# A change to a kernel

A Trainium2 kernel in raw Bass. Each change is traced through the code before it is run; then its result is given, and at the end why.

## The inputs

From the reference program:

~~~python
D_MODEL = 1024
BATCH = 1
SEQ = 512
DEPTH = 1
MEM_LEN = 256
HG_HEADS = 4
HG_DK = 128
HG_DV = 128
HG_WIDTH = HG_HEADS * HG_DV
HG_CHUNK = 64
SG_GROUPS = 4
SG_DIM = 128
SG_WIDTH = SG_GROUPS * SG_DIM
SG_CHUNK = 128
MIX_WIDTH = HG_WIDTH + SG_WIDTH
IN_WIDTH = 4 * HG_WIDTH + 2 * SG_WIDTH
X_HEADS = 4
X_HEAD_DIM = D_MODEL // X_HEADS
D_FF = 2816
ALPHA = (2.0 * DEPTH) ** 0.25
BETA = (8.0 * DEPTH) ** -0.25
LN_EPS = 1e-5
GRID_W = 64
CTX_LEN = 256
D_BRANCH = D_MODEL // 2
NA_HEAD_DIM = 64
NA_HEADS = D_BRANCH // NA_HEAD_DIM
WIN_ROWS = 8
WIN_COLS = 16
Q_COLS = 16
BAND_COLS = min(Q_COLS + WIN_COLS, GRID_W)
SHORT_CONV_W = 3
CONF_CONV_W = 31
N_BRANCH = 3
EPS = 1e-6
NEG_INF = -1e30
A_Q = 0 * D_BRANCH
A_K = 1 * D_BRANCH
A_V = 2 * D_BRANCH
A_Z = 3 * D_BRANCH
B_B = 4 * D_BRANCH
B_C = 5 * D_BRANCH
B_V = 6 * D_BRANCH
B_Z = 7 * D_BRANCH
C_GLU = 8 * D_BRANCH
C_Z = 10 * D_BRANCH
GATES = 11 * D_BRANCH
D_IN = GATES + N_BRANCH * D_MODEL
_drawn_inputs = setup_inputs
def setup_inputs(seed=0):
    out = dict(first_inputs(seed))
    for name, value in second_inputs(seed + 1).items():
        if name != "x":
            out[name + "_2"] = value
    return out
def setup_inputs(seed=0):
    import zlib
    import numpy as np
    out = dict(_drawn_inputs(seed))
    spreads = {}
    factors = {'ln1_b': 3.6,
     'hg_norm_g': 3.753,
     'sg_ln_g': 5.224,
     'sg_ln_b': 8.0,
     'sg_b_s': 3.923,
     'ln2_b': 4.285,
     'mem_ln_g': 8.0,
     'mem_ln_b': 8.0,
     'ln3_b': 4.113,
     'ln4_b': 4.294,
     'ctx_2': 3.162,
     'q_norm_g_2': 8.0,
     'k_norm_g_2': 8.0,
     'rpb_2': 41.192,
     'conv_conf_b_2': 8.0,
     'ln_conf_g_2': 6.695,
     'ln_conf_b_2': 26.2}
    for name, (base, spread) in spreads.items():
        noise = np.random.default_rng([zlib.crc32(name.encode()), seed]).standard_normal(out[name].shape)
        drawn = base * np.exp(spread * noise) if base else spread * noise
        out[name] = __import__('jax').numpy.asarray(drawn.astype(out[name].dtype))
    for name, factor in factors.items():
        out[name] = (out[name] * factor).astype(out[name].dtype)
    return out
~~~

## The kernel

This version passes the check below. Parts that the changes do not touch are left out, as marked.

~~~python
from contextlib import ExitStack
import concourse.bass as bass
import numpy as np
from concourse import mybir
F32 = mybir.dt.float32
F32R = mybir.dt.float32r
I32 = mybir.dt.int32
ACT = mybir.ActivationFunctionType
ALU = mybir.AluOpType
AX = mybir.AxisListType.X
P = 128
T = 512
D = 1024
KD = D // P
TB = T // P
F_FF = 2816
KF = F_FF // P
M = 256
# ... lines 19 to 21 left out
KW = W5 // P
ALPHA = 2.0 ** 0.25
# ... lines 24 to 27 left out
HD = 64
ROWS, GRID = 8, 64
QC, BAND = 16, 32
NCB = GRID // QC
# ... lines 32 to 39 left out
RING = 4
SB = 8
S_FFN1 = 0
S_DOWN1 = S_FFN1 + 2 * KF
DOWN_STRIPS = 3
# ... lines 45 to 49 left out
S_CTXK = S_XQ + KD
S_XO = S_CTXK + KW
S_CTXV = S_XO + KD
S_FFN2 = S_CTXV + KW
S_DOWN2 = S_FFN2 + 2 * KF
# ... lines 55 to 62 left out
G_DOWN1 = G_FFN1 + 2 * KF
G_MIX = G_DOWN1 + KD
G_WOUT = G_MIX + 24
G_MEMK = G_WOUT + KD
ADA_STRIPS = 24
# ... lines 68 to 70 left out
G_PV = G_CTXK + KW
UNITS = 2 * XH
G_XO = G_PV + UNITS
G_CTXV = G_XO + KD
G_FFN2 = G_CTXV + MB
G_DOWN2 = G_FFN2 + 2 * KF
# ... lines 77 to 88 left out
class Nth:
    def __init__(self, base, per=0, i=0):
        assert per % RING == 0
        self.base, self.per, self.i = base, per, i
        self.slot = base % RING
        self.turn = base // RING + (per // RING) * i if per else base // RING
        self.n = base + per * i if per else base
    def plus(self, k):
        return Nth(self.base + k, self.per, self.i)
def ge(eng, sem, value):
    if not (isinstance(value, int) and value <= 0):
        eng.wait_ge(sem, value)
class Chain:
    def __init__(self, eng, sem):
        self.eng, self.sem, self.n, self.extra = eng, sem, 0, 0
# ... lines 104 to 113 left out
def hybrid_blocks(nc, stream, ada_in, cond_in, x_in, mem_in, ctx_in, cols_in, const_in, mask_in, rows_in, wst_in, band_in, rpb_in,
                  out):
    with ExitStack() as ctx:
        def sem(name):
            return ctx.enter_context(nc.semaphore(name))
# ... lines 119 to 121 left out
        aux = ctx.enter_context(nc.psum_tensor("aux", [P, 4, T], F32))
# ... lines 123 to 126 left out
        with ExitStack() as ph:
            cond_row = sb("cond_row", [P, 2, D], F32, ph)
            ada_prod = sb("ada_prod", [P, 2, D], F32, ph)
        a_hi = sb("a_hi", [P, KD, T], F32R)
        a_lo = sb("a_lo", [P, KD, T], F32R)
# ... lines 132 to 136 left out
        mean_d = sb("mean_d", [P, P])
        mean_w = sb("mean_w", [P, P])
# ... lines 139 to 145 left out
        zsum, rstd = work[:, 0], work[:, 1]
        sq = sb("sq", [P, 2, T])
        ctxk = sb("ctxk", [P, KW, M])
        ctxv = sb("ctxv", [P, MB, W5])
        ada_w = [ctxk[:].rearrange("p c t -> p (c t)"), ctxv[:].rearrange("p c t -> p (c t)")]
        def col(name, c=0, n=1):
            at, _ = COLS[name]
            return cols[:, at + c:at + c + n]
        with ExitStack() as ph:
            hid_hi = sb("hid_hi", [P, KF, T], F32R, ph)
            hid_lo = sb("hid_lo", [P, KF, T], F32R, ph)
# ... lines 157 to 174 left out
        with ExitStack() as ph:
            side = sb("side", [P, KD, M], F32, ph)
            side_hi = sb("side_hi", [P, KD, M], F32R, ph)
            side_lo = sb("side_lo", [P, KD, M], F32R, ph)
# ... lines 179 to 218 left out
        strip_done = sem("strip_done")
        proj_read = [sem(f"proj_read{b}") for b in range(RING)]
        in_cols, in_const, in_mask, in_mem, in_ctx, in_band = (
            sem(n) for n in ("in_cols", "in_const", "in_mask", "in_mem", "in_ctx", "in_band"))
        in_x = [sem(f"in_x{n}") for n in range(4)]
        const_set = sem("const_set")
        dve_step, act_step = sem("dve_step"), sem("act_step")
        x_hi, x_lo = sem("x_hi"), sem("x_lo")
        in_cond, cond_silu = sem("in_cond"), sem("cond_silu")
        hid_h, hid_l = sem("hid_h"), sem("hid_l")
# ... lines 229 to 234 stand in the diff
        lb_max, lb_exp = sem("lb_max"), sem("lb_exp")
        m_sig, m_f, m_k, m_lf, m_b, m_fresh, m_zero = (
            sem(n) for n in ("m_sig", "m_f", "m_k", "m_lf", "m_b", "m_fresh", "m_zero"))
        l_diff, l_exp, l_fac, l_mm, l_put = (
            sem(n) for n in ("l_diff", "l_exp", "l_fac", "l_mm", "l_put"))
        i_diff, i_expd, i_expb, i_ke, i_qe, i_tr, i_ket, i_kv, i_state, i_o, i_copy, i_osq, i_ms, i_std, i_on = (
            sem(n) for n in ("i_diff", "i_expd", "i_expb", "i_ke", "i_qe", "i_tr", "i_ket", "i_kv", "i_state", "i_o",
# ... lines 242 to 257 left out
        LN_EXP = "natural_log_exp_and_others"
        def inverse_root(chain, dst, src, eps):
            chain.link(nc.scalar.activation(dst, src, ACT.Ln, bias=eps_c[:, eps:eps + 1]))
            return nc.scalar.activation(dst, dst, ACT.Exp, scale=-0.5)
        def result(eng, st, g):
            eng.wait_ge(strip_done, st.n + 1)
            return proj[:, g.slot]
        def split_hi(act, st):
            if isinstance(st.n, int) and st.n >= STRIPS:
                return
            act.wait_ge(raw_in[st.slot], 16 * st.turn + 16)
            ge(act, strip_done, st.n - (RING - 1))
            nc.scalar.activation(w_hi[:, st.slot], raw[:, st.slot], ACT.Copy).then_inc(hi_ready, 1)
        def split_lo(dve, st):
            if isinstance(st.n, int) and st.n >= STRIPS:
                return
            dve.wait_ge(hi_ready, st.n + 1)
            nc.vector.tensor_tensor(w_lo[:, st.slot], raw[:, st.slot], w_hi[:, st.slot].bitcast(F32),
                                    ALU.subtract).then_inc(lo_ready, 1)
        def product(dst, wh, wl, xh, xl, start, stop, moving_weights=False):
# ... lines 278 to 282 left out
        def feature_strip(pe, st, g, xh, xl, first=0, blocks=SB, last=True, order=None, ready=None, n=T, blk0=0):
            pe.wait_ge(lo_ready, st.n + 1)
            if first == 0:
                ge(pe, proj_read[g.slot], g.turn)
            for j, k in enumerate(order or range(blocks)):
                if ready:
                    ready(k)
                at = (blk0 + k) * P
                mm = product(proj[:, g.slot, :n], w_hi[:, st.slot, at:at + P], w_lo[:, st.slot, at:at + P],
                             xh[:, first + k], xl[:, first + k], first == 0 and j == 0, last and j == blocks - 1)
            mm.then_inc(strip_done, 1)
        def strip_pair(pe, st, g, xh, xl, ready, order=None):
# ... lines 295 to 305 left out
        def token_strip(pe, st, q, groups, xh, xl, ready=None):
            pe.wait_ge(lo_ready, st.n + 1)
            for kk in range(2):
# ... lines 309 to 311 left out
                for t, g in enumerate(groups):
                    if k == 0:
                        ge(pe, proj_read[g.slot], g.turn)
                    mm = product(proj[:, g.slot], w_hi[:, st.slot, kk * W5:(kk + 1) * W5],
                                 w_lo[:, st.slot, kk * W5:(kk + 1) * W5], xh[:, k, t * P:(t + 1) * P],
# ... lines 317 to 352 stand in the diff
                pe.wait_ge(zsum_step, m.z0 + 1 + m.chunks)
                nc.tensor.matmul(aux[:, 0, :m.n], m.mean[:], zsum[:, :m.n], start=True, stop=True).then_inc(n_mean, 1)
                return
            pe.wait_ge(zsum_step, m.z0 + m.chunks)
            nc.tensor.matmul(aux[:, 0], m.mean[:], zsum, start=True, stop=False)
            g = m.groups[-1]
            pe.wait_ge(proj_read[g.slot], g.turn + 1)
            nc.tensor.matmul(aux[:, 0], m.mean[:], h[:, KD - 1], start=False, stop=True).then_inc(n_mean, 1)
        def pe_stats(pe, m):
            if m.summed:
                pe.wait_ge(n_acc, m.a0 + m.chunks - 1)
# ... lines 364 to 372 stand in the diff
                nc.vector.tensor_tensor(m.src[:, c], m.src[:, c], aux[:, 0, :m.n], ALU.subtract).then_inc(n_cent, 1)
        def act_squares(act, m, ready=None, shift=None, lo=0, hi=None):
            if lo == 0:
                nc.scalar.preload_act_table_set(LN_EXP)
            for c in range(lo, hi or m.chunks):
                if m.ck is None:
                    ready(c)
                else:
                    act.wait_ge(n_cent, 8 * m.ck + c + 1)
                if c >= 2 and m.summed:
                    act.wait_ge(n_acc, m.a0 + max(1, c - 2))
                elif c >= 2:
                    act.wait_ge(n_stat, m.t0 + c - 1)
                nc.scalar.activation(sq[:, c % 2, :m.n], m.src[:, c], ACT.Square,
                                     bias=shift(c) if shift else 0.0).then_inc(n_sq, 1)
        def act_std(act, m, chain):
            act.wait_ge(n_stat, m.t0 + (1 if m.summed else m.chunks))
            inverse_root(chain, rstd[:, :m.n], aux[:, 1, :m.n], m.eps).then_inc(n_std, 1)
        def dve_normalise(dve, m, lo=0, hi=None, before=None):
            if lo == 0:
                dve.wait_ge(n_std, m.k + 1)
            for c in range(lo, m.chunks + 1 if hi is None else hi):
# ... lines 395 to 400 stand in the diff
                    dve.wait_ge(n_hi, m.h0 + c)
                    nc.vector.scalar_tensor_tensor(m.lo[:, c - 1], m.dst[:, c - 1], m.shift(c - 1),
                                                   m.hi[:, c - 1].bitcast(F32), ALU.add,
                                                   ALU.subtract).then_inc(n_lo, 1)
        def act_hi(act, m, lo=0, hi=None):
            for c in range(lo, m.chunks if hi is None else hi):
                act.wait_ge(n_xn, m.c0 + c + 1)
                nc.scalar.activation(m.hi[:, c], m.dst[:, c], ACT.Identity, bias=m.shift(c)).then_inc(n_hi, 1)
        def pool_shift(pool, m):
            for c in range(m.chunks):
# ... lines 411 to 421 stand in the diff
                                        sq[:, c % 2, :m.n], ALU.add).then_inc(n_acc, 1)
        def pool_sum(pool, m, ready):
            ge(pool, n_mean, m.ck)
            nc.gpsimd.memset(zsum[:, :m.n], 0.0).then_inc(zsum_step, 1)
            for c in range(m.chunks):
                ready(c)
                pool.wait_ge(zsum_step, m.z0 + 1 + c)
                nc.gpsimd.tensor_tensor(zsum[:, :m.n], zsum[:, :m.n], m.src[:, c], ALU.add).then_inc(zsum_step, 1)
        def pool_residual_sum(pool, m, beside=None):
            ge(pool, n_mean, m.ck)
            nc.gpsimd.memset(zsum, 0.0).then_inc(zsum_step, 1)
            for c in range(KD - 1):
                g = m.groups[c]
                pool.wait_ge(proj_read[g.slot], g.turn + 1)
                pool.wait_ge(zsum_step, m.z0 + 1 + c)
                nc.gpsimd.tensor_tensor(zsum, zsum, h[:, c], ALU.add).then_inc(zsum_step, 1)
                if c == 1 and beside:
# ... lines 439 to 462 stand in the diff
                    strip_pair(pe, Nth(s0), Nth(g0), a_hi, a_lo, ready)
                for j in range(2 if first and pair else 0, 4):
                    feature_strip(pe, Nth(s0 + j, 4, i), Nth(g0 + j, 4, i), a_hi, a_lo,
                                  ready=ready if first and j == 0 else None)
# ... lines 467 to 481 stand in the diff
                    st, g = Nth(s0 + j, 4, i), Nth(g0 + j, 4, i)
                    split_hi(act, st.plus(3))
                    if j % 2 == 0:
                        res = result(act, st, g)
                        if not first:
                            act.wait_ge(proj_read[g.plus(1).slot], g.plus(1).turn)
                        nc.scalar.activation(sq[:, j // 2], res, ACT.Silu).then_inc(proj_read[g.slot], 1)
                    else:
                        act.wait_ge(proj_read[g.slot], g.turn + 1)
                        hc = hid_hi[:, bass.ds(2 * i + j // 2, 1)].rearrange("p a t -> p (a t)") if not first \
# ... lines 492 to 496 left out
        def dve_ffn(dve, s0, g0, hid0):
            def two(i, first):
                for j in range(4):
                    st, g = Nth(s0 + j, 4, i), Nth(g0 + j, 4, i)
                    split_lo(dve, st.plus(3))
                    if j % 2:
                        gate_g = Nth(g0 + j - 1, 4, i)
                        res = result(dve, st, g)
                        dve.wait_ge(proj_read[gate_g.slot], gate_g.turn + 1)
                        nc.vector.tensor_tensor(work[:, j // 2], sq[:, j // 2], res,
                                                ALU.mult).then_inc(proj_read[g.slot], 1)
                        dve.wait_ge(hid_h, hid0 + j // 2 + 1 + 2 * i)
                        a, b = (x[:, bass.ds(2 * i + j // 2, 1)].rearrange("p a t -> p (a t)") if not first
                                else x[:, j // 2] for x in (hid_lo, hid_hi))
                        nc.vector.tensor_tensor(a, work[:, j // 2], b.bitcast(F32), ALU.subtract).then_inc(hid_l, 1)
# ... lines 512 to 529 stand in the diff
                dve.wait_ge(cond_silu, 1)
            for c in range(2):
# ... lines 532 to 546 stand in the diff
                [P, 3 * KD, 2]), ALU.add).then_inc(ada_out, 1)
        def act_only_splits(act, s0, lo, hi):
            for n in range(lo, hi):
                split_hi(act, Nth(s0 + n + 3))
        def dve_only_splits(dve, s0, lo, hi):
            for n in range(lo, hi):
                split_lo(dve, Nth(s0 + n + 3))
# ... lines 554 to 599 left out
        def dve_put(dve, lev):
# ... lines 601 to 603 left out
            if lev < LEVELS - 1:
# ... lines 605 to 607 left out
                for b in range(2):
                    part = slice(HB * b, HB * (b + 1))
                    dst = score[part, :, :, part].rearrange("p c h (b two n) -> p (c h) b two n", two=2,
# ... lines 611 to 654 left out
        def pe_mix(pe):
            for i in range(24):
                st = Nth(S_MIX + i)
                if 8 <= i < 16:
                    g0 = G_MIX + (i // 4) * 4
# ... lines 660 to 709 left out
        def act_mix(act, chain):
# ... lines 711 to 717 left out
            for i in range(24):
                st, g = Nth(S_MIX + i), Nth(G_MIX + i)
                split_hi(act, st.plus(3))
                if i < 4:
                    res = result(act, st, g)
# ... lines 723 to 727 left out
                if 4 <= i < 8:
                    res = result(act, st, g)
# ... lines 730 to 751 left out
                if 16 <= i < 20:
                    res = result(act, st, g)
# ... lines 754 to 770 left out
                if i >= 20:
                    res = result(act, st, g)
# ... lines 773 to 778 left out
        def dve_mix(dve, chain):
# ... lines 780 to 784 left out
            def gating(gg):
# ... lines 786 to 788 left out
                dst = aux[:, gg].rearrange("p (c t) -> p c t", c=TB)
# ... lines 790 to 793 left out
            for i in range(24):
# ... lines 795 to 833 left out
                if i == 16:
                    for t in range(TB):
                        dve.wait_ge(proj_read[Nth(G_MIX + 12 + t).slot], Nth(G_MIX + 12 + t).turn + 1)
                        for gg in range(HH):
                            last = nc.vector.bn_stats(bnst[:, 4 * t + gg], sv[:, t, gg * P:(gg + 1) * P])
# ... lines 839 to 876 left out
            gating(3)
            mix_lo_of(6)
            mix_lo_of(7)
            split_lo(dve, Nth(S_WOUT + 3))
        def pool_mix(pool):
# ... lines 882 to 888 stand in the diff
            for dst, src in ((levmask[:].rearrange("p l t -> p (l t)"), mask_in[:, 0:LEVELS * 64]),
                             (idmask[:], mask_in[:, LEVELS * 64:]),
                             (wst[:].rearrange("p g t -> p (g t)"), wst_in),
                             (rows[:].rearrange("p a t -> p (a t)"), rows_in.partition_broadcast(P))):
                pool.dma_start(dst, src).then_inc(in_mask, 16)
# ... lines 894 to 937 left out
        def pe_attention(pe):
# ... lines 939 to 952 left out
            def turn(u):
# ... lines 954 to 981 left out
        def dve_attention(dve, chain):
# ... lines 983 to 992 left out
            def take(u):
                dve.wait_ge(a_hi_s, u + 1)
                hd, pr = u // 2, u % 2
                dst = (x[:, 2 * hd:2 * hd + 2, pr * M:(pr + 1) * M] for x in (a_lo, a_hi))
                lo, hi = dst
# ... lines 998 to 1073 left out
        def pe_ctxv(pe, lo, hi):
            for n in range(lo, hi):
                token_strip(pe, Nth(S_CTXV + n), n, [Nth(G_CTXV + t) for t in range(MB)], side_hi, side_lo)
# ... lines 1077 to 1088 left out
        def grid(x, rows, at, n, r0=0):
# ... lines 1090 to 1243 left out
        CONV_TAPS = {2: 5, 3: 5, 4: 4, 5: 2, 6: 3, 7: 4, 8: 4, 9: 4}
# ... lines 1245 to 1249 left out
        def dve_conv(dve, c, step, chain):
# ... lines 1251 to 1257 left out
            for tap in range(t0, t0 + CONV_TAPS[step]):
                src = glu[:, tap:tap + T]
# ... lines 1260 to 1267 left out
        def dve_na(dve, i, first, chain):
# ... lines 1269 to 1281 left out
            for j in range(NA_STRIPS):
# ... lines 1283 to 1314 left out
                if j == 10:
                    res = result(dve, st, g)
# ... lines 1317 to 1333 left out
                if j == 11:
                    dve.wait_ge(u_pv, UN + UN * i)
                    dst = chunk(y[:, 0], i).rearrange("p (r b q) -> p r b q", b=NCB, q=QC)
                    src = aux[:, 3].rearrange("p (b r q) -> p r b q", b=NCB, q=QC)
                    nc.vector.tensor_tensor(dst, src, nza[:].rearrange("p (r b q) -> p r b q", b=NCB, q=QC),
                                            ALU.mult).then_inc(na_ya, 1)
        def pool_na(pool, i, first):
            if not first:
                pool.wait_ge(u_max, UN * i)
            src = rpb_in[:, 2 * i:2 * i + 2] if first else rpb_in[:, bass.ds(2 * i, 2)]
# ... lines 1344 to 1357 left out
        def pe_merge(pe, i, first, fill=None):
# ... lines 1359 to 1379 left out
        def act_merge(act, i, first, fill=None):
# ... lines 1381 to 1395 left out
        def dve_merge(dve, i, first, chain, fill=None):
            link = chain.link
            for q in range(RING):
                n = RING * i + q
                for j in range(MERGE_STRIPS):
# ... lines 1401 to 1406 left out
                    for br in ((0, 1), (2,))[j - 3]:
# ... lines 1408 to 1410 left out
                        res = result(dve, st, gb)
# ... lines 1412 to 1423 left out
        def _(sp):
            def load(s, t, t_int):
                if t_int:
                    sp.wait_ge(lo_ready, RING * t + s - RING + 1)
                src = stream[RING * t + s] if isinstance(t, int) else \
# ... lines 1429 to 1437 left out
                    load(s, t, 1)
        @block.gpsimd
        def _(pool):
            for dst, value in ((ones_full, 1.0), (mean_d, 1.0 / D), (mean_w, 1.0 / W5), (mean_p, 1.0 / P)):
                nc.gpsimd.memset(dst[:], value).then_inc(const_set, 1)
# ... lines 1443 to 1449 stand in the diff
            pool.wait_ge(mix_lo, HH)
            pool.wait_ge(mix_lo_pool, HH)
            pool.dma_start(side[:], mem_in).then_inc(in_mem, 16)
            pool_sum(pool, MEMN, lambda c: pool.wait_ge(in_mem, 16) if c == 0 else None)
            pool_residual_sum(pool, LN2, beside=lambda: pool_squares(pool, MEMN))
            pool_shift(pool, LN2)
# ... lines 1456 to 1465 stand in the diff
            nc.gpsimd.memset(glu[:], 0.0).then_inc(b_edge, 1)
            pool.dma_start(band[:].rearrange("p k t -> p (k t)"), band_in).then_inc(in_band, 16)
            pool.wait_ge(in_band, 16)
            pool.wait_ge(ck_ready, 1)
            for t in range(MB):
                g = Nth(G_CTXV + t)
                pool.wait_ge(proj_read[g.slot], g.turn + 1)
# ... lines 1473 to 1477 left out
        def _(act):
# ... lines 1479 to 1484 left out
            for c in range(KD):
                act.wait_ge(in_x[c // 2], 16)
                nc.scalar.activation(a_hi[:, c], h[:, c], ACT.Copy).then_inc(x_hi, 1)
            split_hi(act, Nth(1))
            split_hi(act, Nth(2))
# ... lines 1490 to 1498 stand in the diff
                act_only_splits(act, S_WOUT, n + 1, n + 2)
                if n == 3:
                    act_squares(act, MEMN)
                if n == 5:
                    act_std(act, MEMN, chain)
# ... lines 1504 to 1513 left out
            for n in range(KD):
# ... lines 1515 to 1518 left out
                if n == 1:
                    act_squares(act, CTXN, ready=lambda c: act.wait_ge(in_ctx, 16), hi=4)
                if n == 2:
                    act_squares(act, CTXN, ready=lambda c: act.wait_ge(in_ctx, 16), lo=4)
                if n == 4:
                    act_std(act, CTXN, chain)
                if 4 <= n < 8:
# ... lines 1526 to 1542 stand in the diff
            act_na(act, 0, True, chain)
            with act.Fori(1, KW) as i:
                chain.enter(2, i - 1)
                act_na(act, i, False, chain)
                chain.leave(KW - 1)
            def split_y(b):
# ... lines 1549 to 1575 left out
        def _(dve):
# ... lines 1577 to 1585 left out
            for c in range(KD):
                dve.wait_ge(x_hi, c + 1)
                nc.vector.tensor_tensor(a_lo[:, c], h[:, c], a_hi[:, c].bitcast(F32), ALU.subtract).then_inc(x_lo, 1)
            split_lo(dve, Nth(1))
            split_lo(dve, Nth(2))
            dve.wait_ge(lb_exp, 1)
            link(nc.vector.tensor_tensor(lbv[:, 3], lbv[:, 1], lbv[:, 2], ALU.add))
            link(nc.vector.reciprocal(lbv[:, 6], lbv[:, 3]))
# ... lines 1594 to 1601 stand in the diff
            dve.wait_ge(n_raw, LN1.r0 + KD)
            for n in range(KD):
                st, g = wout_at(n)
                nc.vector.scalar_tensor_tensor(h[:, n], result(dve, st, g), 1.0 / ALPHA, h[:, n], ALU.mult,
                                               ALU.add).then_inc(proj_read[g.slot], 1)
                split_lo(dve, st.plus(4))
# ... lines 1608 to 1618 left out
            for which in range(2):
                nc.vector.scalar_tensor_tensor(mod_a[:, which], modv[:, KD:2 * KD, which], 1.0, col("norm_g", 0, KD),
                                               ALU.add, ALU.mult).then_inc(mod_ready, 1)
            dve_only_splits(dve, S_MEMK, 14, 16)
            for n in range(KD):
                split_lo(dve, Nth(S_XQ + n + 3))
                if n == 4:
                    dve.wait_ge(mod_ready, 2)
                if 4 <= n < 8:
# ... lines 1628 to 1641 stand in the diff
            with dve.Fori(1, KW) as i:
                chain.enter(NA_LINKS, i - 1)
                dve_na(dve, i, False, chain)
                chain.leave(KW - 1)
            def split_y(b):
                for k in range(KW):
# ... lines 1648 to 1662 left out
            for n in range(KD):
                st, g = Nth(S_WO + n), Nth(G_WO + n)
                split_lo(dve, st.plus(3))
                nc.vector.scalar_tensor_tensor(h[:, n], result(dve, st, g), modv[:, 2 * KD + n, 0:1], h[:, n],
                                               ALU.mult, ALU.add).then_inc(proj_read[g.slot], 1)
        @block.tensor
# ... lines 1669 to 1677 stand in the diff
            strip_pair(pe, *wout_at(0), mix_h, mix_l, mix_ready, order=MIX_ORDER)
            for n in range(2, KD):
                if n == 6:
                    pe_stats(pe, MEMN)
                feature_strip(pe, *wout_at(n), mix_h, mix_l)
                if n == 3:
# ... lines 1684 to 1689 left out
            for n in range(KD):
                feature_strip(pe, Nth(S_XQ + n), Nth(G_XQ + n), a_hi, a_lo,
                              ready=lo_ready_of(pe, LN2) if n == 0 else None)
                if n == 3:
                    pe_stats(pe, CTXN)
            pe_attention(pe)
            pe_ctxk_norm(pe)
# ... lines 1697 to 1713 stand in the diff
                pe_na(pe, i, False)
            pe_mean(pe, CONFN)
            pe_merge(pe, 0, True, [lambda: pe_stats(pe, CONFN), lambda: None, lambda: None])
            with pe.Fori(1, KD // RING) as i:
                pe_merge(pe, i, False)
            for n in range(KD):
# ... lines 1720 to 1726 left out
def down_strips(w):
    blocks = feature_major(w)
# ... lines 1729 to 1826 left out
~~~

## The check

Each version is built for the chip and then run in the instruction-level simulator with its race detector on. The run must end, and the outputs must be finite and agree with the reference within bounds. A version can fail by a data race, a semaphore race, a deadlock, NaN or inf, wrong values, a read of memory that it has not written, or a refusal by the build. The simulator fills memory that was never written with NaN and refuses most reads of bytes that still belong to an earlier tile.

## Change 1, to the kernel above

~~~diff
--- before.py
+++ after.py
@@ -229,6 +229,8 @@
         zsum_step, n_mean, n_cent, n_sq, n_acc, n_stat, n_std, n_xn, n_hi, n_raw, n_lo = (
             sem(n) for n in ("zsum_step", "n_mean", "n_cent", "n_sq", "n_acc", "n_stat", "n_std", "n_xn",
                              "n_hi", "n_raw", "n_lo"))
+        r_sum, r_mid, r_shift, r_sq, r_acc, r_mean, r_ms, r_var, r_cent = (
+            sem(n) for n in ("r_sum", "r_mid", "r_shift", "r_sq", "r_acc", "r_mean", "r_ms", "r_var", "r_cent"))
         ada_load = [sem(f"ada_load{n}") for n in range(2)]
         ada_step, ada_out = sem("ada_step"), sem("ada_out")
         mod_ready = sem("mod_ready")
@@ -317,36 +319,39 @@
                                  xl[:, k, t * P:(t + 1) * P], k == 0, k == KD - 1, moving_weights=True)
             mm.then_inc(strip_done, 1)
         class Norm:
-            def __init__(self, k, ck, n, chunks, src, dst, gain, shift, hi, lo, eps, mean, groups=None):
+            def __init__(self, k, ck, n, chunks, src, dst, gain, shift, hi, lo, eps, mean, groups=None,
+                         r=None):
                 self.k, self.ck, self.n, self.chunks, self.src, self.dst = k, ck, n, chunks, src, dst
                 self.gain, self.shift, self.hi, self.lo, self.eps, self.mean = gain, shift, hi, lo, eps, mean
                 self.c0 = 8 * k
+                self.r = r
+                self.q0 = {1: 0, 2: 8, 3: 16, 6: 24, 7: 32}.get(k)
                 self.summed = k in (1, 3)
                 self.a0 = {1: 0, 3: 7}.get(k)
-                self.t0 = (0, 8, 9, 17, 18, 26, 34, 42)[k]
+                self.t0 = {1: 0, 2: 1, 3: 9, 6: 10, 7: 18}.get(k)
                 self.h0 = {0: 0, 1: 8, 2: 16, 3: 24, 4: 32, 6: 40}.get(k)
                 self.r0 = {0: 0, 2: 8, 4: 16, 5: 24}.get(k)
-                self.z0 = (0, 8, 17, 25, 33, 41)[ck or 0]
+                self.z0 = (0, 9, 17)[ck or 0]
                 self.groups = groups
         def wout_at(n):
             return Nth(S_WOUT + n), Nth(G_WOUT + n)
         def groups_of(g0):
             return [Nth(g0 + c) for c in range(KD)]
-        LN1 = Norm(0, 0, T, KD, h, h, lambda c: col("ln1_g", c), lambda c: col("ln1_b", c), a_hi, a_lo, 0, mean_d,
-                   groups_of(G_DOWN1))
-        MEMN = Norm(1, 1, M, KD, side, side, lambda c: col("mem_g", c), lambda c: col("mem_b", c), side_hi, side_lo,
+        LN1 = Norm(0, None, T, KD, h, h, lambda c: col("ln1_g", c), lambda c: col("ln1_b", c), a_hi, a_lo, 0, mean_d,
+                   groups_of(G_DOWN1), 0)
+        MEMN = Norm(1, 0, M, KD, side, side, lambda c: col("mem_g", c), lambda c: col("mem_b", c), side_hi, side_lo,
                     1, mean_d)
-        LN2 = Norm(2, 2, T, KD, h, h, lambda c: col("ln2_g", c), lambda c: col("ln2_b", c), a_hi, a_lo, 0, mean_d,
+        LN2 = Norm(2, 1, T, KD, h, h, lambda c: col("ln2_g", c), lambda c: col("ln2_b", c), a_hi, a_lo, 0, mean_d,
                    [wout_at(c)[1] for c in range(KD)])
         CTXN = Norm(3, None, M, KD, side, side, lambda c: mod_a[:, 1, c:c + 1], lambda c: modv[:, c, 1:2],
                     side_hi, side_lo, 2, mean_d)
-        LN3 = Norm(4, 3, T, KD, h, h, lambda c: col("ln3_g", c), lambda c: col("ln3_b", c), a_hi, a_lo, 0, mean_d,
-                   groups_of(G_XO))
-        LN4 = Norm(5, 4, T, KD, h, h, lambda c: col("ln4_g", c), lambda c: col("ln4_b", c), None, None, 0, mean_d,
-                   groups_of(G_DOWN2))
+        LN3 = Norm(4, None, T, KD, h, h, lambda c: col("ln3_g", c), lambda c: col("ln3_b", c), a_hi, a_lo, 0, mean_d,
+                   groups_of(G_XO), 1)
+        LN4 = Norm(5, None, T, KD, h, h, lambda c: col("ln4_g", c), lambda c: col("ln4_b", c), None, None, 0, mean_d,
+                   groups_of(G_DOWN2), 2)
         MODN = Norm(6, None, T, KD, h, hm, lambda c: mod_a[:, 0, c:c + 1], lambda c: modv[:, c, 0:1], a_hi, a_lo, 2,
                     mean_d)
-        CONFN = Norm(7, 5, T, KW, y[:, 2], y[:, 2], lambda c: col("lnc_g", c), lambda c: col("lnc_b", c), None, None,
+        CONFN = Norm(7, 2, T, KW, y[:, 2], y[:, 2], lambda c: col("lnc_g", c), lambda c: col("lnc_b", c), None, None,
                      2, mean_w)
         def pe_mean(pe, m):
             if not m.groups:
@@ -364,9 +369,91 @@
                 nc.tensor.matmul(aux[:, 1, :m.n], m.mean[:], rstd[:, :m.n], start=True, stop=True).then_inc(n_stat, 1)
                 return
             for c in range(m.chunks):
-                pe.wait_ge(n_sq, m.c0 + c + 1)
+                pe.wait_ge(n_sq, m.q0 + c + 1)
                 nc.tensor.matmul(aux[:, 1, :m.n], m.mean[:], sq[:, c % 2, :m.n], start=(c == 0),
                                  stop=(c == m.chunks - 1)).then_inc(n_stat, 1)
+        def residual_done(eng, m, c):
+            eng.wait_ge(proj_read[m.groups[c].slot], m.groups[c].turn + 1)
+        def pool_running(pool, m):
+            for c in (1, 2, 3):
+                residual_done(pool, m, c)
+                if c == 1:
+                    residual_done(pool, m, 0)
+                else:
+                    pool.wait_ge(r_sum, 5 * m.r + c - 1)
+                nc.gpsimd.tensor_tensor(zsum, h[:, 0] if c == 1 else zsum, h[:, c], ALU.add).then_inc(r_sum, 1)
+            pool.wait_ge(r_mid, m.r + 1)
+            for c in (5, 6):
+                residual_done(pool, m, c)
+                if c == 5:
+                    pool.wait_ge(r_shift, 8 * m.r + 5)
+                else:
+                    pool.wait_ge(r_sum, 5 * m.r + 4)
+                nc.gpsimd.tensor_tensor(zsum, h[:, 4] if c == 5 else zsum, h[:, c], ALU.add).then_inc(r_sum, 1)
+        def pe_mid(pe, m):
+            pe.wait_ge(r_sum, 5 * m.r + 3)
+            ge(pe, r_shift, 8 * m.r)
+            nc.tensor.matmul(aux[:, 2], mean_w[:], zsum, start=True, stop=True).then_inc(r_mid, 1)
+        def pe_moments(pe, m, beside=None):
+            pe.wait_ge(r_sum, 5 * m.r + 5)
+            ge(pe, r_cent, 8 * m.r)
+            nc.tensor.matmul(aux[:, 0], mean_d[:], zsum, start=True, stop=False)
+            pe.wait_ge(r_acc, 6 * m.r + 6)
+            nc.tensor.matmul(aux[:, 1], mean_d[:], rstd, start=True, stop=False)
+            if beside:
+                beside()
+            residual_done(pe, m, KD - 1)
+            nc.tensor.matmul(aux[:, 0], mean_d[:], h[:, KD - 1], start=False, stop=True).then_inc(r_mean, 1)
+            pe.wait_ge(r_sq, 9 * m.r + KD)
+            nc.tensor.matmul(aux[:, 1], mean_d[:], sq[:, 1], start=False, stop=True).then_inc(r_ms, 1)
+        def dve_shift(dve, m):
+            dve.wait_ge(r_mid, m.r + 1)
+            for c in range(KD):
+                if c == 4:
+                    residual_done(dve, m, 4)
+                nc.vector.tensor_tensor(h[:, c], h[:, c], aux[:, 2], ALU.subtract).then_inc(r_shift, 1)
+        def act_square(act, m, c):
+            if c == 0:
+                nc.scalar.preload_act_table_set(LN_EXP)
+            if c <= 4:
+                act.wait_ge(r_shift, 8 * m.r + c + 1)
+            else:
+                residual_done(act, m, c)
+            if c >= 2:
+                act.wait_ge(r_acc, 6 * m.r + max(1, c - 2))
+            nc.scalar.activation(sq[:, c % 2], h[:, c], ACT.Square).then_inc(r_sq, 1)
+        def dve_add_square(dve, m, c):
+            dve.wait_ge(r_sq, 9 * m.r + c + 1)
+            if c > 1:
+                dve.wait_ge(r_acc, 6 * m.r + c - 1)
+            nc.vector.tensor_tensor(rstd, sq[:, 0] if c == 1 else rstd, sq[:, c % 2], ALU.add).then_inc(r_acc, 1)
+        def dve_residual_of(dve, m, c, st, factor):
+            g = m.groups[c]
+            res = result(dve, st, g)
+            if c >= 5:
+                dve.wait_ge(r_shift, 8 * m.r + c + 1)
+            nc.vector.scalar_tensor_tensor(h[:, c], res, factor, h[:, c], ALU.mult,
+                                           ALU.add).then_inc(proj_read[g.slot], 1)
+        def dve_recentre(dve, m, c):
+            if c == KD - 1:
+                dve.wait_ge(r_sq, 9 * m.r + KD)
+            nc.vector.tensor_tensor(h[:, c], h[:, c], aux[:, 0], ALU.subtract).then_inc(r_cent, 1)
+        def act_mean_square(act, m):
+            act.wait_ge(r_mean, m.r + 1)
+            act.wait_ge(r_acc, 6 * m.r + 6)
+            nc.scalar.activation(sq[:, 0], aux[:, 0], ACT.Square).then_inc(r_sq, 1)
+        def act_running_std(act, m, chain):
+            act.wait_ge(r_var, m.r + 1)
+            inverse_root(chain, rstd, rstd, m.eps).then_inc(n_std, 1)
+        def dve_variance(dve, m):
+            dve.wait_ge(r_mean, m.r + 1)
+            dve_recentre(dve, m, 0)
+            dve_recentre(dve, m, 1)
+            dve.wait_ge(r_sq, 9 * m.r + KD + 1)
+            dve.wait_ge(r_ms, m.r + 1)
+            nc.vector.tensor_tensor(rstd, aux[:, 1], sq[:, 0], ALU.subtract).then_inc(r_var, 1)
+            dve_recentre(dve, m, 2)
+            dve_recentre(dve, m, 3)
         def dve_centre(dve, m):
             dve.wait_ge(n_mean, m.ck + 1)
             for c in range(m.chunks):
@@ -395,6 +482,10 @@
                 if c < m.chunks:
                     if before is not None:
                         dve.wait_ge(n_raw, before.r0 + c + 1)
+                    if m.r is not None:
+                        if 1 <= c <= 4:
+                            dve_recentre(dve, m, c + 3)
+                        dve.wait_ge(r_cent, 8 * m.r + c + 1)
                     nc.vector.scalar_tensor_tensor(m.dst[:, c], m.src[:, c], m.gain(c), rstd[:, :m.n], ALU.mult,
                                                    ALU.mult).then_inc(n_xn, 1)
                 if c >= 1 and m.lo is not None:
@@ -411,11 +502,11 @@
                 if m.hi is not None:
                     pool.wait_ge(n_lo, m.h0 + c + 1)
                 else:
-                    pool.wait_ge(n_sq, MODN.c0 + c + 1)
+                    pool.wait_ge(n_sq, MODN.q0 + c + 1)
                 nc.gpsimd.tensor_scalar(m.dst[:, c], m.dst[:, c], 1.0, m.shift(c), ALU.mult, ALU.add).then_inc(n_raw, 1)
         def pool_squares(pool, m):
             for c in range(1, m.chunks):
-                pool.wait_ge(n_sq, m.c0 + c + 1)
+                pool.wait_ge(n_sq, m.q0 + c + 1)
                 if c > 1:
                     pool.wait_ge(n_acc, m.a0 + c - 1)
                 nc.gpsimd.tensor_tensor(rstd[:, :m.n], sq[:, 0, :m.n] if c == 1 else rstd[:, :m.n],
@@ -439,24 +530,6 @@
                     beside()
         def lo_ready_of(pe, m):
             return lambda k: pe.wait_ge(n_lo, m.h0 + k + 1)
-        def dve_residual(dve, s0, g0, factor, per_out=1, before=None):
-            if before is not None:
-                dve.wait_ge(n_raw, before.r0 + KD)
-            with dve.Fori(0, KD // RING) as i:
-                for q in range(RING):
-                    for j in range(per_out):
-                        st = Nth(s0 + q * per_out + j, RING * per_out, i)
-                        split_lo(dve, st.plus(3))
-                    g = Nth(g0 + q, RING, i)
-                    res = result(dve, st, g)
-                    hc = h[:, bass.ds(RING * i + q, 1)].rearrange("p a t -> p (a t)")
-                    nc.vector.scalar_tensor_tensor(hc, res, factor, hc, ALU.mult,
-                                                   ALU.add).then_inc(proj_read[g.slot], 1)
-        def act_splits(act, s0, n):
-            assert n % RING == 0
-            with act.Fori(0, n // RING) as i:
-                for q in range(RING):
-                    split_hi(act, Nth(s0 + 3 + q, RING, i))
         def pe_ffn(pe, s0, g0, ready, pair=False):
             def two(i, first):
                 if first and pair:
@@ -467,15 +540,15 @@
             two(0, True)
             with pe.Fori(1, KF // 2) as i:
                 two(i, False)
-        def pe_down(pe, s0, g0, hid0):
-            with pe.Fori(0, KD // RING) as i:
-                for q in range(RING):
-                    for j in range(DOWN_STRIPS):
-                        if q == 0:
-                            pe.wait_ge(hid_l, hid0 + min(KF, SB * (j + 1)))
-                        feature_strip(pe, Nth(s0 + q * DOWN_STRIPS + j, RING * DOWN_STRIPS, i), Nth(g0 + q, RING, i),
-                                      hid_hi, hid_lo, first=SB * j, blocks=min(SB, KF - SB * j),
-                                      last=(j == DOWN_STRIPS - 1))
+        def pe_down(pe, s0, g0, hid0, m):
+            for c in range(KD):
+                for j in range(DOWN_STRIPS):
+                    if c == 0:
+                        pe.wait_ge(hid_l, hid0 + min(KF, SB * (j + 1)))
+                    feature_strip(pe, Nth(s0 + c * DOWN_STRIPS + j), Nth(g0 + c), hid_hi, hid_lo, first=SB * j,
+                                  blocks=min(SB, KF - SB * j), last=(j == DOWN_STRIPS - 1))
+                if c == 4:
+                    pe_mid(pe, m)
         def act_ffn(act, s0, g0):
             def two(i, first):
                 for j in range(4):
@@ -512,18 +585,36 @@
             two(0, True)
             with dve.Fori(1, KF // 2) as i:
                 two(i, False)
-        def act_down_ada(act):
-            act.dma_start(ada_w[0], ada_in[0]).then_inc(ada_load[0], 16)
-            act.wait_ge(strip_done, S_DOWN1)
-            act.dma_start(cond_row[:].rearrange("p c k -> p (c k)"), cond_in.partition_broadcast(P)).then_inc(in_cond, 16)
-            for a in range(ADA_STRIPS):
-                split_hi(act, Nth(S_DOWN1 + a + 3))
-                if a == 0:
-                    act.wait_ge(in_cond, 16)
-                    nc.scalar.activation(cond_row[:], cond_row[:], ACT.Silu).then_inc(cond_silu, 1)
-                if a + 1 < ADA_STRIPS:
-                    ge(act, ada_step, 2 * a)
-                    act.dma_start(ada_w[(a + 1) % 2], ada_in[a + 1]).then_inc(ada_load[(a + 1) % 2], 16)
+        DOWN_SQUARES = {16: (0, 1), 17: (2, 3), 18: (4,), 19: (5,), 22: (6,)}
+        DOWN_ADDS = {17: (1,), 18: (2, 3), 19: (4,), 20: (5,), 23: (6,)}
+        XO_SQUARES = {5: (0, 1, 2, 3), 6: (4, 5), 7: (6,)}
+        XO_ADDS = {5: (1, 2), 6: (3, 4), 7: (5, 6)}
+        def act_down(act, s0, m, beside=None):
+            for a in range(DOWN_STRIPS * KD):
+                split_hi(act, Nth(s0 + a + 3))
+                if beside:
+                    beside(a)
+                for c in DOWN_SQUARES.get(a, ()):
+                    act_square(act, m, c)
+        def dve_down(dve, s0, m, beside=None):
+            for a in range(DOWN_STRIPS * KD):
+                split_lo(dve, Nth(s0 + a + 3))
+                if beside:
+                    beside(a)
+                for c in DOWN_ADDS.get(a, ()):
+                    dve_add_square(dve, m, c)
+                c, j = a // DOWN_STRIPS, a % DOWN_STRIPS
+                if j == DOWN_STRIPS - 1:
+                    dve_residual_of(dve, m, c, Nth(s0 + a), 0.5 / ALPHA)
+                    if c == 4:
+                        dve_shift(dve, m)
+        def act_ada(act, a):
+            if a == 0:
+                act.wait_ge(in_cond, 16)
+                nc.scalar.activation(cond_row[:], cond_row[:], ACT.Silu).then_inc(cond_silu, 1)
+            if a + 1 < ADA_STRIPS:
+                ge(act, ada_step, 2 * a)
+                act.dma_start(ada_w[(a + 1) % 2], ada_in[a + 1]).then_inc(ada_load[(a + 1) % 2], 16)
         def dve_ada(dve, a):
             dve.wait_ge(ada_load[a % 2], 16 * (a // 2 + 1))
             if a == 0:
@@ -532,15 +623,6 @@
                 ge(dve, ada_step, 2 * a + c - 1)
                 nc.vector.scalar_tensor_tensor(ada_prod[:, c], ada_w[a % 2], 1.0, cond_row[:, c], ALU.mult, ALU.mult,
                                                accum_out=modv[:, a, c:c + 1]).then_inc(ada_step, 1)
-        def dve_down_ada(dve):
-            for a in range(ADA_STRIPS):
-                st, g = Nth(S_DOWN1 + a), Nth(G_DOWN1 + a // DOWN_STRIPS)
-                split_lo(dve, st.plus(3))
-                dve_ada(dve, a)
-                if a % DOWN_STRIPS == DOWN_STRIPS - 1:
-                    hc = h[:, a // DOWN_STRIPS]
-                    nc.vector.scalar_tensor_tensor(hc, result(dve, st, g), 0.5 / ALPHA, hc, ALU.mult,
-                                                   ALU.add).then_inc(proj_read[g.slot], 1)
         def dve_ada_bias(dve):
             dve.wait_ge(ada_step, 2 * ADA_STRIPS)
             nc.vector.tensor_tensor(modv[:], modv[:], col("b_ada", 0, 3 * KD).unsqueeze(2).to_broadcast(
@@ -882,7 +964,7 @@
             pool.wait_ge(hid_l, KF)
             pool.wait_ge(strip_done, S_MIX)
             nc.gpsimd.memset(score[:].rearrange("p c h t -> p (c h t)"), 0.0).then_inc(m_zero, 1)
-            pool.wait_ge(n_mean, 1)
+            pool.wait_ge(r_mean, 1)
             nc.gpsimd.memset(work[:, 0], 1.0).then_inc(m_fresh, 1)
             pool.wait_ge(m_fresh, 1)
             nc.gpsimd.memset(work[:, 0, 0:T:P], 0.0).then_inc(m_fresh, 1)
@@ -1443,7 +1525,7 @@
             for n, value in enumerate((LN_EPS / ALPHA ** 2, LN_EPS, EPS, 0.0)):
                 nc.gpsimd.memset(eps_c[:, n:n + 1], value).then_inc(const_set, 1)
             pool.wait_ge(hid_l, KF)
-            pool_residual_sum(pool, LN1)
+            pool_running(pool, LN1)
             pool.wait_ge(in_cols, 16)
             pool_shift(pool, LN1)
             pool_mix(pool)
@@ -1456,10 +1538,11 @@
             pool.wait_ge(n_lo, MEMN.h0 + KD)
             pool.dma_start(side[:], ctx_in).then_inc(in_ctx, 16)
             pool_squares(pool, CTXN)
-            pool_residual_sum(pool, LN3)
+            pool.wait_ge(n_mean, 2)
+            pool_running(pool, LN3)
             pool_shift(pool, LN3)
             pool.wait_ge(hid_l, 2 * KF)
-            pool_residual_sum(pool, LN4)
+            pool_running(pool, LN4)
             pool_shift(pool, LN4)
             pool.wait_ge(n_lo, MODN.h0 + KD)
             nc.gpsimd.memset(cv[:], 0.0).then_inc(b_edge, 1)
@@ -1490,9 +1573,13 @@
             act.wait_ge(lb_max, 2)
             nc.scalar.activation(lbv[:, 1:3], lbv[:, 1:3], ACT.Exp).then_inc(lb_exp, 1)
             act_ffn(act, S_FFN1, G_FFN1)
-            act_down_ada(act)
-            act_squares(act, LN1)
-            act_std(act, LN1, chain)
+            act.dma_start(ada_w[0], ada_in[0]).then_inc(ada_load[0], 16)
+            act.wait_ge(strip_done, S_DOWN1)
+            act.dma_start(cond_row[:].rearrange("p c k -> p (c k)"), cond_in.partition_broadcast(P)).then_inc(in_cond, 16)
+            act_down(act, S_DOWN1, LN1, lambda a: act_ada(act, a))
+            act_square(act, LN1, KD - 1)
+            act_mean_square(act, LN1)
+            act_running_std(act, LN1, chain)
             act_hi(act, LN1)
             act_mix(act, chain)
             for n in range(KD):
@@ -1526,17 +1613,23 @@
                     act_hi(act, CTXN, *MEM_HI_PARTS[n - 4])
             act_attention(act)
             act_ctxk_norm(act, chain)
-            act_only_splits(act, S_XO, 0, KD)
-            act_squares(act, LN3)
-            act_only_splits(act, S_CTXV, 0, 2)
-            act_std(act, LN3, chain)
+            for n in range(KD):
+                split_hi(act, Nth(S_XO + n + 3))
+                for c in XO_SQUARES.get(n, ()):
+                    act_square(act, LN3, c)
+            act_only_splits(act, S_CTXV, 0, 1)
+            act_square(act, LN3, KD - 1)
+            act_mean_square(act, LN3)
+            act_only_splits(act, S_CTXV, 1, 2)
+            act_running_std(act, LN3, chain)
             act_only_splits(act, S_CTXV, 2, 4)
             act_ctxv_take(act)
             act_hi(act, LN3)
             act_ffn(act, S_FFN2, G_FFN2)
-            act_splits(act, S_DOWN2, DOWN_STRIPS * KD)
-            act_squares(act, LN4)
-            act_std(act, LN4, chain)
+            act_down(act, S_DOWN2, LN4)
+            act_square(act, LN4, KD - 1)
+            act_mean_square(act, LN4)
+            act_running_std(act, LN4, chain)
             act_squares(act, MODN, ready=lambda c: act.wait_ge(n_xn, LN4.c0 + c + 1), shift=LN4.shift)
             act_std(act, MODN, chain)
             act_hi(act, MODN)
@@ -1594,8 +1687,8 @@
             link(nc.vector.tensor_tensor(lbv[:, 4], lbv[:, 1], lbv[:, 6], ALU.mult))
             link(nc.vector.tensor_scalar(lbv[:, 5], lbv[:, 4], -1.0, 1.0, ALU.mult, ALU.add))
             dve_ffn(dve, S_FFN1, G_FFN1, 0)
-            dve_down_ada(dve)
-            dve_centre(dve, LN1)
+            dve_down(dve, S_DOWN1, LN1, lambda a: dve_ada(dve, a))
+            dve_variance(dve, LN1)
             dve_normalise(dve, LN1)
             dve_ada_bias(dve)
             dve_mix(dve, chain)
@@ -1628,14 +1721,22 @@
                     dve_normalise(dve, CTXN, *MEM_PARTS[n - 4])
             dve_attention(dve, chain)
             dve_ctxk_norm(dve)
-            dve_residual(dve, S_XO, G_XO, 1.0 / ALPHA, before=LN2)
-            dve_centre(dve, LN3)
-            dve_only_splits(dve, S_CTXV, 0, 2)
-            dve_only_splits(dve, S_CTXV, 2, 4)
+            dve.wait_ge(n_raw, LN2.r0 + KD)
+            for n in range(KD):
+                split_lo(dve, Nth(S_XO + n + 3))
+                for c in XO_ADDS.get(n, ()):
+                    dve_add_square(dve, LN3, c)
+                dve_residual_of(dve, LN3, n, Nth(S_XO + n), 1.0 / ALPHA)
+                if n == 4:
+                    dve_shift(dve, LN3)
+            dve_only_splits(dve, S_CTXV, 0, 1)
+            dve_variance(dve, LN3)
+            dve_only_splits(dve, S_CTXV, 1, 4)
             dve_normalise(dve, LN3)
             dve_ffn(dve, S_FFN2, G_FFN2, KF)
-            dve_residual(dve, S_DOWN2, G_DOWN2, 0.5 / ALPHA, DOWN_STRIPS, before=LN3)
-            dve_centre(dve, LN4)
+            dve.wait_ge(n_raw, LN3.r0 + KD)
+            dve_down(dve, S_DOWN2, LN4)
+            dve_variance(dve, LN4)
             dve_normalise(dve, LN4)
             dve_normalise(dve, MODN, before=LN4)
             dve_na(dve, 0, True, chain)
@@ -1669,9 +1770,8 @@
         def _(pe):
             pe.wait_ge(const_set, 8)
             pe_ffn(pe, S_FFN1, G_FFN1, lambda k: pe.wait_ge(x_lo, k + 1))
-            pe_down(pe, S_DOWN1, G_DOWN1, 0)
-            pe_mean(pe, LN1)
-            pe_stats(pe, LN1)
+            pe_down(pe, S_DOWN1, G_DOWN1, 0, LN1)
+            pe_moments(pe, LN1)
             pe.wait_ge(in_const, 16)
             pe_mix(pe)
             mix_ready = lambda k: pe.wait_ge(mix_lo, k - HH + 1) if k >= HH else pe.wait_ge(mix_lo_pool, k + 1)
@@ -1697,17 +1797,15 @@
             for u in range(UNITS - RING, UNITS):
                 g = Nth(G_PV + u)
                 pe.wait_ge(proj_read[g.slot], g.turn + 1)
-            with pe.Fori(0, KD // RING) as i:
-                for q in range(RING):
-                    feature_strip(pe, Nth(S_XO + q, RING, i), Nth(G_XO + q, RING, i), a_hi, a_lo)
-            pe_mean(pe, LN3)
-            pe_ctxv(pe, 0, 2)
-            pe_stats(pe, LN3)
-            pe_ctxv(pe, 2, 4)
+            for n in range(KD):
+                feature_strip(pe, Nth(S_XO + n), Nth(G_XO + n), a_hi, a_lo)
+                if n == 4:
+                    pe_mid(pe, LN3)
+            pe_moments(pe, LN3, beside=lambda: pe_ctxv(pe, 0, 1))
+            pe_ctxv(pe, 1, 4)
             pe_ffn(pe, S_FFN2, G_FFN2, lo_ready_of(pe, LN3), pair=True)
-            pe_down(pe, S_DOWN2, G_DOWN2, KF)
-            pe_mean(pe, LN4)
-            pe_stats(pe, LN4)
+            pe_down(pe, S_DOWN2, G_DOWN2, KF, LN4)
+            pe_moments(pe, LN4)
             pe_stats(pe, MODN)
             pe_na(pe, 0, True)
             with pe.Fori(1, KW) as i:
~~~

### Trace

1. The diff by hunk.
- Nine `r_*` semaphores are added.
- `Norm` gains `r` and `q0`; `t0`, `z0` and the `ck` values are renumbered.
- The running statistics helpers are new. They use zsum (`work[:,0]`), rstd (`work[:,1]`), `sq`, `h` and `aux` banks 0, 1, 2.
- `dve_normalise` interleaves recentring.
- `pool_shift` and `pool_squares` use `q0`.
- The looped residual, split and down helpers are removed; `pe_down` is unrolled with `pe_mid`.
- `act_down`, `dve_down` and their schedules are new.
- The pool mix wait becomes `r_mean, 1`.
- All five engine programs call the new helpers for LN1, LN3 and LN4.

2. Renumbering. The old-path norms now run MEMN, LN2, CTXN, MODN, CONFN.
- n_sq increments are 8, 8, 8, 8 and then CONFN, so `q0` = 0, 8, 16, 24, 32.
- n_stat increments are 1 (summed), 8, 1, 8, so `t0` = 0, 1, 9, 10, 18.
- zsum_step: MEMN gives 1+8 = 9 and LN2 gives 1+7 = 8, so `z0` = 0, 9, 17. LN2's PE wait is 9+8 = 17, exactly the total.
- n_mean and n_cent: MEMN is ck 0, LN2 is 1, CONFN is 2, with 8 centres each for the first two.

All agree. n_std, n_xn, n_hi, n_lo and n_raw keep eight norms, and each new norm still increments them.

3. Is the arithmetic right? `pe_mid` multiplies h0+h1+h2+h3 by `mean_w` = 1/512, and 4·128 = 512, so bank 2 holds the mean of four chunks. `dve_shift` subtracts it from all eight chunks. Chunks 5 to 7 are shifted before their residual is added, which commutes. Chunks 0 to 3 now total zero, so the `mean_d` product of h4+h5+h6, plus h7, is the complete 1024-feature mean. Bank 1 sums rstd (squares 0 to 6) and `sq[:,1]` (square 7). E[x²] minus `sq[:,0]` = mean² gives the variance, and eight recentres remove the mean. The shift before squaring limits cancellation. The values close.

4. Pool, r=0. c=1 waits for residuals 1 and 0, giving r_sum 1; c=2 waits 1; c=3 waits 2. PE waits 3 and increments r_mid. c=5 waits r_mid before overwriting zsum, then residual 5 and r_shift 5 for h4; c=6 waits r_sum 4. Five increments match `5 * m.r`. Could Pool read h5 unshifted? Residual 5 is issued after `dve.wait_ge(r_shift, 8*m.r+6)`, so no.

5. Does the down schedule lock? PE finishes strip 14 and waits r_sum 3, which needs residuals 0 to 3; DVE supplies the last at a=11. At a=14 DVE does residual 4 and then waits r_mid. PE has strip 14 from `split_lo` at a=11, so r_mid arrives. ACT at a=16 splits strip 19 first, then waits r_shift 1 and 2. At a=17 ACT square 2 waits r_acc 1; DVE a=17 needs hi of strip 20, split before that square, and r_sq 2, so it adds. Squares 4 and 5 wait r_acc 2 and 3, from DVE a=18. Square 6 at a=22 waits r_acc 4 and residual 6, done at a=20. Add 6 at a=23 waits r_sq 7. There is no cycle. The ada waits remain one strip behind: ACT a=16 waits ada_step 32, which DVE a=15 completes.

6. XO. PE stops after strip 4 for residuals 0 to 3. DVE n=4 has its hi strip from ACT n=4 and then shifts. ACT n=5 splits, then squares 0 to 3, with 2 and 3 waiting r_acc 1; DVE n=5 add 1 needs only r_sq 2. ACT n=6 squares 4 and 5 wait r_acc 2 and 3; DVE n=6 gives 3 after r_sq 4. ACT n=7 square 6 waits r_acc 4; DVE adds 5 and 6 before residual 7. PE's r_acc 6 wait precedes CTXV strip 0, whose split was made at XO n=5. Its groups wait on XO reads 4 and 5, already reachable. ACT's split of CTXV+4 waits for CTXV strip 0, done before r_mean. DVE's split of CTXV+4 follows ACT's, which does not wait for r_var. This closes too.

7. `sq` reuse. Square c overwrites `sq[:,c%2]`, read by add c-2, and the wait is `max(1, c-2)`. `act_mean_square` overwrites slot 0 after r_acc 6. r_sq rises 9 per norm, matching `9 * m.r`. MODN's first squares follow r_var, which follows r_ms and DVE's read of `sq[:,0]`.

8. rstd and zsum. DVE's first rstd write follows strip results whose strips needed hid_l, so FFN use of `work` is over. `dve_variance` overwrites rstd only after r_ms, later than both PE reads in program order; the Trainium skill's TensorE page states matmuls complete in order. Every add waits the preceding r_acc. Pool in mix overwrites `work[:,0]` after r_mean, later than PE's zsum read. LN3 waits n_mean 2, and LN4 waits hid_l 2·KF. CONFN waits only n_mean 2, but Pool has already passed MODN's n_lo, which follows LN4.

9. `h`. Recentres 0 to 6 follow r_sq 7, reached by add 6; recentre 7 waits r_sq 8. PE's h7 read and Pool's h4 to h6 reads precede r_mean. Normalise of c waits `r_cent, 8r+c+1`; at c=1..4 it issues recentres 4..7, so the counts are always available.

10. Banks. The PE groups in banks 0 and 1 are open together. The Trainium skill's PSUM page makes clearing local to a bank, so neither erases the other. Bank 0 is read late, through recentre 7, but the next strips that need LN outputs wait n_lo. The next `pe_mid` write to bank 2 waits r_shift. After LN4, MODN's bank 1 write follows n_sq, itself after normalise.

11. One suspicion stays: after r_mean, `act_mean_square` reads `aux[:,0]` while DVE recentres 0 and 1 read the same bank. Nothing orders them. That skill page counts two reads by different engines in one bank and quadrant as a collision. Both only read, so no ordinary race on bytes exists; whether the detector flags a read pair is not shown by the code. It is the chief risk.

12. Legality. Each DVE instruction has one PSUM tensor input (bank 0, 1 or 2) beside SBUF, Pool touches only SBUF, and the matmuls use F32 512-column operands. No buffer grows. The full semaphore total cannot be formed from the printed lines.

13. Counts, waits and arithmetic all close. The riskiest new access is the late bank 0 reading in `dve_recentre`; against rewriting it is closed by `ge(pe, r_cent, 8 * m.r)` and n_lo, while the ACT/DVE read pair remains a possible bank conflict. The forecast is a pass, with that pair as the leading alternative.

Verdict before the run: it passes the check (chance of passing: 75 in 100).

### Result

The version failed with a data race.

~~~text
PsumBankConflict: PSUM bank conflict (core 0): Activation READ(aux) and the earlier DVE READ(aux) both use PSUM bank 4, partitions 0-31, and nothing orders them: the earlier instruction is DVE instruction #203 and engine Activation is only synchronized with DVE instructions through #201.
Prior Instruction I-2590 : DVE TensorTensor out=[dt.float32@h_set+512:[[4096, 128], [1, 512]]] in=[dt.float32@h_set+512:[[4096, 128], [1, 512]], dt.float32@aux_set:[[2048, 128], [1, 512]]] op=AluOpType.subtract  update:S[r_cent]++1
Current Instruction I-689 : ACT Activation wait:S[r_acc]>=6 out=[dt.float32@sq_set:[[1024, 128], [1, 512]]] in=[dt.float32@aux_set:[[2048, 128], [1, 512]], 0, 1, 0] func=ActivationFunctionType.Square  update:S[r_sq]++1
~~~

## Trying a fix

Step 11 found this. `S[r_acc]>=6` makes the Activation LN1's `act_mean_square`; `h_set+512` makes DVE #203 `dve_recentre(dve, m, 1)`. Both read `aux[:, 0]`, PSUM bank 4. Every recentre must follow `r_sq` count `9 * m.r + KD + 1`; moving that wait in `dve_variance` covers all three norms.

~~~diff
--- before.py
+++ after.py
@@ -448,7 +448,7 @@
         def dve_variance(dve, m):
             dve.wait_ge(r_mean, m.r + 1)
+            dve.wait_ge(r_sq, 9 * m.r + KD + 1)
             dve_recentre(dve, m, 0)
             dve_recentre(dve, m, 1)
-            dve.wait_ge(r_sq, 9 * m.r + KD + 1)
             dve.wait_ge(r_ms, m.r + 1)
             nc.vector.tensor_tensor(rstd, aux[:, 1], sq[:, 0], ALU.subtract).then_inc(r_var, 1)
~~~

ACT's bank read now completes before the first recentre, and the later six follow in DVE order. No count changes. No lock arises: `act_mean_square` needs only `r_mean` and `r_acc` 6, both reached before any recentre, and ACT's preceding CTXV split does not need `dve_variance`. The remaining risk is a second fault hidden behind the first, chiefly in left-out users of `aux` or `work` around LN3; the printed waits order them, so a pass is likely. Chance of passing: 80 in 100.

The patched version passed the check.

The run confirms the patch, though not on a chip. It cures the fault and gives up the overlap of recentres 0 and 1 with ACT's Square. "Every recentre must follow" is too strong: ACT could instead wait for recentres 0 and 1, since the later six already followed `r_sq`. "The printed waits order them" guesses at left-out users of `aux` and `work`. No other printed place needs mending.

## Why change 1 failed

The Trainium skill's PSUM page gives the deciding rule: two different engines must not touch one bank and quadrant at the same time, reads against reads included.

Before the change, the printed norm code kept the readers apart: DVE read bank 0 in `dve_centre`, and ACT read only bank 1, in `act_std`.

A chip would be harmed if the reads overlap: the same page measures `PSUM_COLLISION`, status 1004 and mostly wrong data. Both reads wait for `r_mean` and neither waits for the other, so they can overlap (not run on a chip).

The trace in hindsight. Step 11 found the exact pair, said "Nothing orders them", and cited the collision rule. It went wrong in leaving open whether the race detector reports a read pair, although that rule makes an unordered pair a fault. Step 13 turned that into a forecast of a pass. The printed code was enough.

Step 2 says that `n_hi`, `n_lo` and `n_raw` keep eight norms and that each new norm increments them. By `h0` the first two serve six norms, by `r0` the third serves four, and LN4 raises neither `n_hi` nor `n_lo`.

Step 1 says that all five engine programs call the new helpers. The diff changes four: Pool, ACT, DVE and PE. The SP program is not changed.

Step 12 says that each DVE instruction has one PSUM tensor input, in bank 0, 1 or 2. `dve_add_square` has none, and `dve_residual_of` reads `proj`, which the strip matmuls write. None of the new DVE instructions has two, so the legality stands.

The counts checked again, eight recentres, nine `r_sq` and six `r_acc` per norm, are right, and the patched version keeps them.

To carry over. When a change lets two of TensorE, ScalarE and VectorE use one PSUM bank and quadrant, check for a wait that orders the two accesses, whichever addresses they touch. A pair that nothing orders there is a fault, even where both only read.
